# A change to a kernel

A Trainium2 kernel in raw Bass. Each change is traced through the code before it is run; then its result is given, and at the end why.

## The inputs

From the reference program:

~~~python
D_MODEL = 1024
BATCH = 1
SEQ = 256
DEPTH = 2
GRID_W = 64
CTX_LEN = 256
N_MIXERS = 2
N_MAMBA = (DEPTH + 1) // 2
N_HYENA = DEPTH // 2
DEEPNORM_ALPHA = (2 * DEPTH) ** 0.25
DEEPNORM_BETA = (8 * DEPTH) ** -0.25
LN_EPS = 1e-5
RMS_EPS = 1e-5
SSM_INNER = 2 * D_MODEL
SSM_HEAD_DIM = 64
SSM_HEADS = SSM_INNER // SSM_HEAD_DIM
SSM_GROUPS = 4
SSM_STATE = 128
SSM_CHUNK = 128
SSM_CONV = 3
SSM_CONV_DIM = SSM_INNER + 2 * SSM_GROUPS * SSM_STATE
SSM_IN_DIM = SSM_INNER + SSM_CONV_DIM + 2 * SSM_HEADS
HYENA_ORDER = 2
HYENA_SHORT = 3
HYENA_EMB = 33
HYENA_FF = 64
HYENA_INNER_MLPS = 2
HYENA_STEEP_DECAY = 0.3
HYENA_GENTLE_DECAY = 1.5
HYENA_TARGET = 1e-2
HYENA_NORM_EPS = 1e-6
PEER_HEADS = 8
PEER_NKEYS = 128
PEER_EXPERTS = PEER_NKEYS * PEER_NKEYS
PEER_DK = 256
PEER_TOPK = 16
PEER_BLOCK = 128
kernel_name = 'hybrid_ssd_hyena_peer_dit'
~~~

## The kernel

This version passes the check below. Parts that the changes do not touch are left out, as marked.

~~~python
import math
from contextlib import ExitStack
import concourse.bass as bass
from concourse import mybir
F32 = mybir.dt.float32
F32R = mybir.dt.float32r
U32 = mybir.dt.uint32
ACT = mybir.ActivationFunctionType
ALU = mybir.AluOpType
AX = mybir.AxisListType
P = 128
D = 1024
KD = D // P
T = 256
TT = T // P
GRID_W = 64
ROWS = T // GRID_W
# ... lines 18 to 20 left out
INNER = 2 * D
HEADS = 32
HD = 64
GROUPS = 4
HPG = HEADS // GROUPS
GW = HPG * HD
XBC_CT = (INNER + 2 * GROUPS * P) // P
# ... lines 28 to 44 stand in the diff
MASKED = 2.0 ** 100
TINY = 2.0 ** -120
WEIGH_FIRST = (16, 18, 20, 23)
ORDER = 2
HY_EPS = 1e-6
HY_FF = 64
HY_EMB = 33
PH = 8
NK = 128
TOPK = 16
HALVED = 5
BY_TILE = (2, 3)
NROW = 2 * PH
LAST_DOTS = 1
# ... lines 59 to 65 stand in the diff
HYENA_STAGED = (1, 2, 2, 3, 4, 5, 6, 7, 9, 10, 11, 11)
HELD_ROWS = 22
# ... lines 68 to 76 left out
V_CW, V_CB, V_NW = 0, 216, 240
V_HCW, V_HCB, V_HB, V_C, V_AB = 256, 328, 352, 368, 384
# ... lines 79 to 82 left out
C_ID, C_LE, C_GE, C_LT, C_GT, C_ONE, C_IOTA = range(7)
# ... lines 84 to 93 left out
    def use(self, key, bank):
        assert key not in self.where, key
        self.where[key] = (bank, self.count[bank], 0)
        self.count[bank] += 1
# ... lines 98 to 121 left out
        self.sem, self.n = sem, 0
# ... lines 123 to 126 left out
def build_program(nc, A, out):
    ctx = ExitStack()
    with ctx:
        build_in(nc, A, out, ctx)
def build_in(nc, A, out, ctx):
    sems = {}
    def sem(name):
        if name not in sems:
            sems[name] = ctx.enter_context(nc.semaphore(name))
# ... lines 136 to 153 stand in the diff
    banks = ctx.enter_context(nc.psum_tensor("bank", [P, 8, 512], F32))
    ps = [banks[:, b, :] for b in range(8)]
    ident = cst[:, C_ID, :]
    with ExitStack() as s:
        sums_later = sb(s, "sum_rows_later", [P, 4, 2 * T], F32R)
    with ExitStack() as s:
        hT = sb(s, "mixer_input_T", [P, KD, 2 * T])
        bcT = sb(s, "BC_T", [P, 8, T])
        work = sb(s, "conv_work_or_state2", [P, 4096])
        btok = sb(s, "B_tokens", [P, 4, GROUPS * P])
        dtb = sb(s, "dt_bias", [2 * HEADS, 1])
        aneg = sb(s, "a_log_rows", [P, 2 * HEADS])
        dskip = sb(s, "d_skip_rows", [P, HEADS])
        dt_t = sb(s, "dt", [P, 4, 2 * HEADS])
        a_t = sb(s, "a", [P, 4, 2 * HEADS])
# ... lines 169 to 175 stand in the diff
                hThi = sb(q, "mixer_input_T_hi", [P, KD, 2 * T], F32R)
                hTlo = sb(q, "mixer_input_T_lo", [P, KD, 2 * T], F32R)
                whi = [sb(q, f"weights_hi{j}", [P, KD, P], F32R) for j in range(2)]
                wlo = [sb(q, f"weights_lo{j}", [P, KD, P], F32R) for j in range(2)]
            with ExitStack() as q:
# ... lines 181 to 183 left out
                xw = [sb(q, f"x_weighted{j}", [P, INNER]) for j in range(2)]
                S1 = sb(q, "state_ctx", [P, 2, INNER])
        with ExitStack() as x:
            sb(x, "first_x_tokens", [P, 2, INNER])
            dtw_split = sb(x, "dt_weights_split", [P, KD, P], F32R)
        with ExitStack() as x:
            sb(x, "first_x_tokens_", [P, 2, INNER])
            out_w = [sb(x, f"out_weights{j}", [P, 2, D]) for j in range(2)]
            uT = sb(x, "output_input_T", [P, TT, INNER // P, P])
            out_w += [sb(x, f"out_weights{j}", [P, 2, D]) for j in range(2, 6)]
# ... lines 194 to 200 stand in the diff
    EM = [EM0, [btok[:, 2 * d:2 * d + 2, :].rearrange("p a b -> p (a b)").rearrange("p (h b) -> p h b", h=HPG) for d in range(2)]]
    cbm = hT[:, 6:8, 0:P]
# ... lines 203 to 206 left out
    step_floor, log_steps = (hT[:, 6 + j, 0:P] for j in range(2))
    one_or_pair = hT[:, 7, P:2 * P]
# ... lines 209 to 218 stand in the diff
    xc = [work[:, 3072 + j * 512:3072 + (j + 1) * 512] for j in range(2)]
    fv = hT[0:HY_FF, 4, 0:8]
    fw1 = hT[0:HY_EMB, 4, 64:128]
    fw2 = hT[0:HY_FF, 4, 128:256].rearrange("p (j b) -> p j b", j=2)
    feat = hT[0:HY_EMB, 5, 0:T]
    hid = hT[0:HY_FF, 0:4, 0:T]
# ... lines 225 to 230 stand in the diff
        prod = sb(s, "dot_products", [P, D])
        dg = [sb(s, f"weight_diagonal{j}", [P, P]) for j in range(DIAG)]
# ... lines 233 to 281 left out
        last = sb(s, f"hyena_weight_block{HYENA_RING - 1}", [P, 2048])
# ... lines 283 to 297 left out
    plan = BankPlan()
    full = [sem(f"bank{b}_full") for b in range(8)]
    read = [sem(f"bank{b}_read") for b in range(8)]
    def plan_peer(l):
# ... lines 302 to 334 left out
        if l == 0:
            for m in range(PIECES):
                for t in range(TT):
                    for side in range(2):
                        plan.use(("hflt", m, t, side), 4 + side)
# ... lines 340 to 356 stand in the diff
    plan.use("sums", 5)
# ... lines 358 to 414 left out
    weight_ring = Ring(wring, [sem(f"weight_block{s}_loaded") for s in range(RING)])
    query_rings = [Ring([w], [sem(f"query_block{b}_loaded")]) for b, w in ((4, late_scores), (5, fc), (6, silu_and_products))]
    hyena_ring = Ring(hring, [sem(f"hyena_weight_block{s}_loaded") for s in range(HYENA_RING)])
    def columns(name, b):
        return A[name][b].rearrange("p (k c) -> p k c", k=KD)
# ... lines 420 to 430 stand in the diff
    def stage(name, b0, aps, done, ring=weight_ring):
        for n, ap in enumerate(aps):
# ... lines 433 to 457 stand in the diff
    stage_ada(1, len(CONV_DOTS) // 2, FRONT_DOTS // 2)
# ... lines 459 to 466 left out
    staged = FRONT_DOTS // 2
    for i, b in enumerate(HYENA_BLOCKS):
        stage("hin", b, [columns("h_in_blocks", b)], lambda n: by_bank(("hu", n)), hyena_ring)
        stage_ada(1, staged, FRONT_DOTS // 2 + HYENA_STAGED[i], hyena_ring)
        staged = FRONT_DOTS // 2 + HYENA_STAGED[i]
# ... lines 472 to 482 left out
    def wait_read(eng, key, i=0):
        b, n = plan(key, i)
        eng.wait_ge(read[b], n + 1)
    def wait_full(eng, key, i=0):
        b, n = plan(key, i)
        eng.wait_ge(full[b], n + 1)
        return b
# ... lines 490 to 492 left out
        before = l * ((UNITS - 1 - slot) // UVR + 1)
# ... lines 494 to 505 left out
    def half_block(name, q):
        ring, n = place[name, q // 2]
        w = ring.buffers[ring.slot(n)[0]]
        return w[:, :].rearrange("p (k c) -> p k c", k=KD)[:, :, (q % 2) * P:(q % 2 + 1) * P]
    def block_in(eng, at):
        ring, n = at
        slot, loaded = ring.slot(n)
        eng.wait_ge(ring.loaded[slot], loaded)
        return ring.buffers[slot]
    def conv_tile(q):
        return CONV_TILES[q]
    def conv_tap(q, i, j):
        c = V_CW + (3 * i + j) * 24 + conv_tile(q)
        return vec[:, c:c + 1]
# ... lines 520 to 530 stand in the diff
                    sp.wait_ge(*ring.done[n - len(ring.buffers)])
                slot = ring.slot(n)[0]
                k = ring.blocks[n].shape[1]
                dst = ring.buffers[slot][:, :].rearrange("p (k c) -> p k c", k=k)
                sp.dma_start(dst, ring.blocks[n]).then_inc(ring.loaded[slot], 16)
        def at(*key):
            return place[key][1]
        def ln_rows(l, j):
            sp.wait_ge(sem("norms_applied"), TT * (2 * l + j))
            sp.dma_start(lnb[:, 0, :], A["ln_g"][l, j].partition_broadcast(P)).then_inc(sem("ln_rows_in"), 16)
            sp.dma_start(lnb[:, 1, :], A["ln_b"][l, j].partition_broadcast(P)).then_inc(sem("ln_rows_in"), 16)
        def ln_row(l):
# ... lines 543 to 569 stand in the diff
            (fv[:, 2:3], A["h_f_b2"][0, 1:2, :].rearrange("o f -> f o")), (fv[:, 3:4], A["h_freq"].rearrange("o f -> f o")),
            (fw1, A["h_f_w1"][0]), (fw2, A["h_f_w2"][0].rearrange("j a b -> a j b")), (feat, A["filter_features"]),
        ]:
            sp.dma_start(dst, src).then_inc(sem("filter_network_in"), 16)
# ... lines 574 to 580 stand in the diff
        wait_full(sp, ("S2", 1, GROUPS - 1))
        for b in (4, 5):
            sp.dma_start(out_w[b], rows("m_out_blocks", b)).then_inc(sem(f"out_weights{b}_in"), 16)
        wait_full(sp, ("yoff", 1, GROUPS - 1, 1))
        for b in (6, 7):
            sp.dma_start(out_w[b], rows("m_out_blocks", b)).then_inc(sem(f"out_weights{b}_in"), 16)
        weights(at("z", 1), at("z", 2) + 1)
        sp.wait_ge(sem("scan_mixed"), 1)
        for b in range(OUT_BLOCKS):
            if b < 4:
                sp.dma_start(out_w[b], rows("m_out_blocks", b)).then_inc(sem(f"out_weights{b}_in"), 16)
            if b + 3 < 8:
                weights(at("z", b + 2) + 1, at("z", b + 3) + 1)
        sp.dma_start(xres[:], A["x"].rearrange("o (t p) d -> p (o t) d", p=P)).then_inc(sem("x_in"), 16)
# ... lines 595 to 597 left out
        def keys(l):
            sp.dma_start(kT[:, :, :], A["p_keys_T"][l].rearrange("p (r k) -> p r k", r=NROW)).then_inc(sem("keys_in"), 16)
# ... lines 600 to 612 left out
        for h in range(2):
            src = columns("wq_blocks0", HALVED)
# ... lines 615 to 664 left out
    def _(pe):
        mm = nc.tensor.matmul
        def begin(key, i=0):
            b, n = plan(key, i)
            pe.wait_ge(read[b], n)
            return b
# ... lines 671 to 679 left out
        def gate_rows(l, j):
            pe.wait_ge(sem("gate_diagonals"), 2 * l + j + 1)
            diagonals = gdiag[:, :] if l else diagonal0[j]
            for h in range(2):
# ... lines 684 to 734 stand in the diff
            for n, terms in enumerate([
# ... lines 736 to 749 left out
        def conv_transposes(r):
            if r in CONV_WITH_CTX:
                n = CONV_WITH_CTX.index(r)
                pe.wait_ge(sem("conv_silu"), r + 1)
                b = begin(("xT", n))
# ... lines 755 to 780 stand in the diff
                j = 3 * d + n
# ... lines 782 to 1198 left out
    def _(pool):
# ... lines 1200 to 1204 left out
        def peer(l):
            for s_ in range(PSTEPS):
                for k in range(TOPK):
# ... lines 1208 to 1221 left out
                    pool.indirect_dma_start(uv[slot][:, :], None, A[f"p_uv{l}"],
                                            bass.IndirectOffsetOnAxis(ap=chosen[:, s_, k:k + 1], axis=0)).then_inc(uv_loaded[slot], 16)
# ... lines 1224 to 1233 stand in the diff
        peer(1)
    @block.scalar
    def _(act):
        f = nc.scalar.activation
# ... lines 1238 to 1284 stand in the diff
            act.wait_ge(sem("scan_rows_in"), 32)
            f(aneg[:], aneg[:], ACT.Exp)
# ... lines 1287 to 1289 left out
            f(dtw[:, 1, :], dtw[:, 1, :], ACT.Exp, scale=-1.0).then_inc(sem("dt_exp"), 1)
        def quad_rows():
            act.wait_ge(sem("scan_constants_in"), 32)
# ... lines 1293 to 1301 stand in the diff
                act.wait_ge(sem("dt_plus_one"), 1)
                f(dtw[:, 3, :], dtw[:, 2, :], ACT.Ln).then_inc(sem("dt_log"), 1)
            elif q == 13:
                b = wait_full(act, "decay")
                f(minus_sums.rearrange("p a h -> p (a h)"), ps[b][:, DC_IF2 * HEADS:(DC_IB3 + 1) * HEADS], ACT.Copy, scale=-1.0)
                f(dec[:, :, :].rearrange("p a b -> p (a b)"), ps[b][:, 0:12 * HEADS], ACT.Exp).then_inc(read[b], 1)
            elif q == 12:
# ... lines 1309 to 1311 left out
                f(a_twice, a_t[:, 2:4, :].rearrange("p c (d h) -> p (c d) h", d=2).unsqueeze(2).to_broadcast([P, 4, 2, HEADS]), ACT.Copy).then_inc(sem("a_twice"), 1)
            elif q == 16:
                copy_out("sums", sums, lambda b: b[0:2 * HEADS, :])
            elif q == XBC_CT:
                f(sums_hi, sums, ACT.Copy).then_inc(sem("sums_hi"), 1)
# ... lines 1317 to 1319 left out
            if q < XBC_CT:
                ct = conv_tile(q)
                c0 = 0 if q in CONV_WITH_CTX else T
                b = wait_full(act, ("xbc", q))
                if q >= 3:
# ... lines 1325 to 1332 stand in the diff
                dst = btok[:, :, (ct - INNER // P) * P:(ct - INNER // P + 1) * P] if ct >= INNER // P else xtok[:, :, ct * P:(ct + 1) * P]
                copy_out(("xT", n), dst, lambda b: b[:, :].rearrange("p (t c) -> p t c", t=4))
            r = q - 2
            if r >= 0:
                wait_read(act, ("xbc", r))
                ct = conv_tile(r)
# ... lines 1339 to 1384 left out
        def normed(g):
            for j in (2 * g, 2 * g + 1):
                b = wait_full(act, ("uT", j))
                for c in range(2):
                    ct = 2 * j + c
                    last = f(uT[:, :, ct, :], ps[b][:, c * T:(c + 1) * T].rearrange("p (t n) -> p t n", t=TT), ACT.Identity,
                             scale=vec[:, V_NW + ct:V_NW + ct + 1])
                last.then_inc(read[b], 1)
        for j in range(8):
# ... lines 1394 to 1396 left out
            if j % 2:
                act.wait_ge(sem("y_gated"), j + 1)
                for t in range(TT):
# ... lines 1400 to 1402 left out
                    f(lnt[:, t, :], yv[:, t, (j // 2) * GW:(j // 2 + 1) * GW], ACT.Square,
                      accum_out=ss[:, n:n + 1]).then_inc(sem("squares_summed"), 1)
# ... lines 1405 to 1569 left out
        def hyena_block(i):
            n = HYENA_BLOCKS[i]
            b = wait_full(act, ("hu", n))
            for c in range(2):
                ct = 2 * n + c
                f(hyena_u(ct), ps[b][:, c * T:(c + 1) * T], ACT.Identity, scale=vec[:, V_HCW + 24 + ct:V_HCW + 24 + ct + 1],
                  bias=vec[:, V_HCB + ct:V_HCB + ct + 1])
# ... lines 1577 to 1600 left out
    def _(dve):
        step = Chain(sem("vector_steps"))
        V = nc.vector
        tt, ts, stt = V.tensor_tensor, V.tensor_scalar, V.scalar_tensor_tensor
        def after(n):
            dve.wait_ge(step.sem, n)
# ... lines 1607 to 1618 stand in the diff
            elif (l, b) == (1, HELD_ROWS):
                dve.wait_ge(sem("held_rows_in"), 32)
# ... lines 1621 to 1634 stand in the diff
            o = V_AB + l * ADA_TILES + part * KD
            after(step(stt(ada[l][:, part, :], ada[l][:, part, :], 1.0 if part in (1, 4) else 0.0, vec[:, o:o + KD], ALU.add, ALU.add)))
        def fold_gain(l, pair):
            o = KD * (2 * l + pair - 1)
            shift, scale = ada[l][:, 3 * pair, :], ada[l][:, 3 * pair + 1, :]
# ... lines 1640 to 1642 left out
        def gate_diagonal(l, j):
            dve.wait_ge(sem("modulation_rows_used"), ada_dots_done[0])
            diagonals = gdiag[:, :] if l else diagonal0[j]
            if l and j:
                wait_full(dve, ("gate", 1, 0, 1))
            tt(diagonals.rearrange("p (k c) -> p k c", k=KD), ident.unsqueeze(1).to_broadcast([P, KD, P]),
               ada[l][:, GATES[j], :].unsqueeze(2).to_broadcast([P, KD, P]), ALU.mult).then_inc(sem("gate_diagonals"), 1)
        def modulate_tile(key, dsts, l, pair, t, banks_=(0, 1)):
            for j in banks_:
# ... lines 1652 to 1656 left out
                last.then_inc(read[b], 1)
# ... lines 1658 to 1661 left out
        def sine_argument(j):
            b = wait_full(dve, ("hid", j))
            ts(hid[:, 1, :], ps[b][0:HY_FF, 0:T], fv[:, j:j + 1], fv[:, 3:4], ALU.add, ALU.mult).then_inc(read[b], 1)
# ... lines 1665 to 1672 left out
            after(n)
# ... lines 1674 to 1711 stand in the diff
            b = wait_full(dve, "dt")
            V.tensor_copy(dtw[:, 0, :], ps[b][:, 0:256]).then_inc(read[b], 1)
        def step_plus_one():
            dve.wait_ge(sem("dt_exp"), 1)
            ts(dtw[:, 2, :], dtw[:, 1, :], 1.0, None, ALU.add).then_inc(sem("dt_plus_one"), 1)
# ... lines 1717 to 1736 left out
            dve.wait_ge(sem("mixer_input_lo"), KD)
# ... lines 1738 to 1755 left out
        def weigh(j):
# ... lines 1757 to 1765 left out
            tt(weighed[j % 3].rearrange("p (h d) -> p h d", h=HEADS), xtok[:, c, :].rearrange("p (h d) -> p h d", h=HEADS),
               bc(wst[:, j, :], HEADS, HD), ALU.mult).then_inc(sem("x_weighted"), 1)
# ... lines 1768 to 1774 left out
        def grid_tap(q, i, j):
# ... lines 1776 to 1778 left out
            r0, r1, c0, c1 = max(0, -di), ROWS - max(0, di), max(0, -dj), GRID_W - max(0, dj)
# ... lines 1780 to 1783 left out
            if (i, j) == (2, 2):
                last.then_inc(read[b], 1)
# ... lines 1786 to 1792 stand in the diff
            elif q == 14:
# ... lines 1794 to 2321 left out
        for part in (3, 4):
# ... lines 2323 to 2342 left out
    fi, c0 = im.copy(), re[:, :P].copy()
# ... lines 2344 to 2390 left out
def channel_columns(np, given):
    def columns(a):
        return a.reshape(-1, P)
    return np.ascontiguousarray(np.concatenate([columns(given[n]) for n in (
        "m_conv_w", "m_conv_b", "m_norm_w", "h_conv_w", "h_conv_b", "h_bias", "c", "c_ctx", "ada_b", "lag_times", "ln_g", "ln_b")]).T)
def column_blocks(np, w):
    return np.ascontiguousarray(w.reshape(KD, P, -1, BLK).transpose(2, 1, 0, 3)).reshape(-1, P, KD * BLK)
def row_blocks(np, w):
    return np.ascontiguousarray(w.reshape(-1, 2, P, w.shape[1]).transpose(0, 2, 1, 3)).reshape(-1, P, 2 * w.shape[1])
INPUTS = ["x", "c", "ctx", "c_ctx", "ada_w", "ada_b", "ln_g", "ln_b", "m_w_in", "m_conv_w", "m_conv_b", "m_a_log",
          "m_dt_bias", "m_d", "m_norm_w", "m_w_out", "h_w_in", "h_conv_w", "h_conv_b", "h_f_w1", "h_f_b1", "h_f_w2",
          "h_f_b2", "h_f_w3", "h_freq", "h_bias", "h_w_out", "p_wq", "p_k1", "p_k2", "p_u", "p_v"]
def kernel(**inputs):
# ... lines 2404 to 2408 left out
    given = {n: np.ascontiguousarray(inputs[n]) for n in INPUTS} | shape_constants(np)
    given["channel_vectors"] = channel_columns(np, given)
    tokens = np.concatenate([given.pop("ctx")[0], given["x"][0]], axis=0)
    given["tokens_T"] = np.ascontiguousarray(tokens.reshape(2 * T, KD, P).transpose(2, 1, 0)).reshape(P, KD * 2 * T)
    w = given["m_w_in"][0][:, INNER + XBC_CT * P:]
    given["dt_weights"] = np.ascontiguousarray(w.reshape(KD, P, 2 * HEADS).transpose(1, 0, 2)).reshape(P, KD * 2 * HEADS)
# ... lines 2415 to 2422 stand in the diff
    given["h_out_blocks"] = row_blocks(np, given["h_w_out"][0])
# ... lines 2424 to 2430 stand in the diff
        given[f"p_uv{l}"] = np.concatenate([u[l], v[l]], axis=1)
    keys = np.concatenate([given.pop("p_k1"), given.pop("p_k2")], axis=1)
    given["p_keys_T"] = np.ascontiguousarray(keys.transpose(0, 3, 1, 2)).reshape(DEPTH, P, NROW * NK)
    for name, a in given.items():
        arrays[f"in_{name}"] = a
        aps[name] = nc.dram_tensor(f"in_{name}", a.shape, mybir.dt.from_np(a.dtype), kind="ExternalInput").ap()
# ... lines 2437 to 2440 left out
~~~

## The check

Each version is built for the chip and then run in the instruction-level simulator with its race detector on. The run must end, and the outputs must be finite and agree with the reference within bounds. A version can fail by a data race, a semaphore race, a deadlock, NaN or inf, wrong values, a read of memory that it has not written, or a refusal by the build. The simulator fills memory that was never written with NaN and refuses most reads of bytes that still belong to an earlier tile.

## Change 1, to the kernel above

~~~diff
--- before.py
+++ after.py
@@ -28,17 +28,18 @@
 CTX_CT = XBC_CT - GROUPS
 GATES = (2, 5)
 PARTS = 6
-ADA_FIRST = (KD + 2, 0)
-FRONT_PARTS = 3
+ADA_FIRST = (2 * KD, 0)
 ADA_TILES = PARTS * KD
-FRONT_ROWS = 3
+FRONT_TILES = 4
+COL = 32
 Z_DOTS = (2,) * 8
 CONV_TILES = (16, 17, 18, 19, 0, 1, 2, 3, 4, 5, 6, 7, 20, 21, 8, 9, 10, 11, 12, 13, 14, 15, 22, 23)
 CONV_WITH_CTX = tuple(q for q, ct in enumerate(CONV_TILES) if ct < CTX_CT)
 OUT_BLOCKS = INNER // P // 2
 CONV_DOTS = tuple((1, m, q) for m, q in enumerate((1, 1, 2, 3, 4, 5, 6, 7, 13, 14, 15, 16, 17, 18)))
 FRONT_DOTS = len(CONV_DOTS) + KD
-HELD_GATE_ROWS = (FRONT_ROWS, FRONT_ROWS + 1)
+HELD_GATE_ROWS = (0, 1)
+SPLITS = 4
 DEFERRED = 2
 SCAN_DOTS = KD - 4
 BIG = 1.0e30
@@ -59,7 +60,7 @@
 BLK = 256
 RING = 4
 HYENA_RING = 5
-LO_BY_VECTOR = 2
+LO_BY_VECTOR = FRONT_TILES
 EARLY_BLOCKS = 2
 HYENA_BLOCKS = (8, 9, 10, 11, 0, 1, 2, 3, 4, 5, 6, 7)
 HYENA_DOTS = (2, 2, 2, 2, 3, 1, 2, 2, 3, 3, 0, 0)
@@ -136,18 +137,22 @@
         return sems[name]
     def sb(scope, name, shape, dt=F32):
         return scope.enter_context(nc.sbuf_tensor(name, shape, dt))
+    def weight_pair(j):
+        with ExitStack() as s:
+            return [sb(s, f"weights_{part}{j}", [P, KD, P], F32R)[:, :, :] for part in ("hi", "lo")]
+    split_pairs = [weight_pair(2)]
     spare_row = sb(ctx, "expert_rows_spare", [P, 2 * D])
     cst = sb(ctx, "constants", [P, 7, P])
     vec = sb(ctx, "channel_vectors", [P, V_COLS])
     xres = sb(ctx, "x_residual", [P, TT, D])
     wring = [sb(ctx, f"weight_block{s}", [P, 2048]) for s in range(RING)]
     lnb = sb(ctx, "ln_gain_bias", [P, 2, D])
+    split_pairs.append(weight_pair(3))
     gate = [sb(ctx, f"gate{j}", [P, D]) for j in range(2)]
-    s_col = sb(ctx, "silu_c_columns", [P, KD, 2])
     silu_and_products = sb(ctx, "silu_c_row_and_products", [P, 2 * D])
     s_row, dotj = (silu_and_products[:, j * D:(j + 1) * D] for j in range(2))
     ada = [sb(ctx, f"modulation_columns{l}", [P, PARTS, KD]) for l in range(DEPTH)]
-    ada_c = sb(ctx, "context_modulation_columns", [P, 2, KD])
+    front_mod = sb(ctx, "front_modulation", [P, KD, 2, 2])
     lnt = sb(ctx, "layer_norm_tmp", [P, 2, 512])
     small = sb(ctx, "layer_norm_small", [P, TT, 24])
     folded = sb(ctx, "folded_bias", [P, KD])
@@ -169,7 +174,7 @@
         dec = sb(s, "decays", [P, 12, HEADS])
         wst = sb(s, "state_weights", [P, 6, HEADS])
         ss = sb(s, "rms", [P, 24])
-        sb(s, "mixer_gap", [P, 64])
+        two_idents = sb(s, "two_identities", [P, 2 * HEADS])
         with ExitStack() as x:
             xtok = sb(x, "x_tokens", [P, 4, INNER])
             with ExitStack() as q:
@@ -194,7 +199,7 @@
     out_w = [bcT[:, :, :].rearrange("p a b -> p (a b)").rearrange("p (k c) -> p k c", k=2),
              btok[:, :, :].rearrange("p a b -> p (a b)").rearrange("p (k c) -> p k c", k=2)] + [w[:, :, :] for w in out_w]
     wdt = xtok[:, 1, 0:KD * 2 * HEADS].rearrange("p (k c) -> p k c", k=KD)
-    dtrow = xtok[0:2 * HEADS, 1, KD * 2 * HEADS:KD * 2 * HEADS + 2 * T]
+    dtrow = xtok[:, 1, KD * 2 * HEADS:KD * 2 * HEADS + 2 * T]
     dthi, dtlo = (dtw_split[:, :, c:c + 2 * HEADS] for c in (0, 2 * HEADS))
     dtw = lnb[:, :, :].rearrange("p a b -> p (a b)")[:, 0:1536].rearrange("p (n c) -> p n c", n=6)
     weighed = [lnb[:, :, :].rearrange("p a b -> p (a b)"), xw[0][:, :], xw[1][:, :]]
@@ -209,10 +214,12 @@
     a_twice = lnt[:, 0, 0:2 * P].rearrange("p (n s h) -> p n s h", n=4, s=2)
     sums, sums_rest = lnt[0:2 * HEADS, 0, :], lnt[:, 1, :]
     sums_hi = EM0[0][0:2 * HEADS, 0:4, :].rearrange("p a b -> p (a b)").bitcast(F32R)
-    front_rows = [w.rearrange("p (m c) -> p m c", m=2) for w in (xw[0][:, :], xw[1][:, :], xtok[:, 3, :])]
     ones_row = lnt[0:1, 0, 0:P]
-    front_parts = [gate[p // 2][0:2, (p % 2) * 512:(p % 2) * 512 + (512, 512, 256)[p]] for p in range(FRONT_PARTS)]
-    c_rows = [s_row[:, :], work[:, 3072:4096]]
+    s_col = lnt[:, 1, 0:KD * COL].rearrange("p (k c) -> p k c", k=KD)
+    front_sums = [lnt[:, j, 256:512] for j in range(2)]
+    front_bias = ss[:, 0:2 * KD].rearrange("p (n k) -> p n k", n=2)
+    group_sum = ss[:, 2 * KD:2 * KD + 2]
+    whi, wlo = zip(*((whi[j][:, :, :], wlo[j][:, :, :]) for j in range(2)), *split_pairs)
     zs = [work[:, j * 512:(j + 1) * 512] for j in range(2)]
     diagonal0 = [work[:, (1 + j) * D:(2 + j) * D] for j in range(2)]
     cacc = [work[:, j * 1024 + 512:j * 1024 + 1024] for j in range(3)]
@@ -225,6 +232,9 @@
     S2 = work[:, :].rearrange("p (a b) -> p a b", a=2)
     yv = xtok[:, 0:2, :]
     gate.append(sb(ctx, "gate2", [P, D]))
+    c_row = dotj[0:1, :]
+    front_rows = [wring[2][:, :], wring[3][:, :], xres[:, :, :].rearrange("p a b -> p (a b)"), lnb[:, :, :].rearrange("p a b -> p (a b)"),
+                  bcT[:, :, :].rearrange("p a b -> p (a b)"), btok[:, :, :].rearrange("p a b -> p (a b)"), work[:, 0:2048], work[:, 2048:4096]]
     with ExitStack() as s:
         tT = sb(s, "t_T", [P, KD, T])
         qT = [sb(s, f"q_T{j}", [P, 2, T]) for j in range(2)]
@@ -340,17 +350,15 @@
                 plan.use(("hnorm", m), 4)
                 for i in range(5):
                     plan.use(("hspec", m, i), 5 - i % 2)
-    for row in range(2):
-        for h in range(2):
-            plan.use(("c_row", row, h), 4 + 2 * row + h)
-    for p in range(FRONT_PARTS):
-        plan.use(("ada0", p), 1 + p)
-    for n in range(2):
-        plan.use(("ada0_columns", n), 4 + n)
-    plan.use("dt_rows", 5)
-    plan.use("dt", 4)
-    for ct in range(XBC_CT):
-        plan.use(("xbc", ct), ct % 4)
+    for h in range(2):
+        plan.use(("c_row", h), 6 + h)
+    for k in range(KD):
+        plan.use(("front_sums", k), 4 + k % 2)
+        plan.use(("front_columns", k), 6 + k % 2)
+    plan.use("dt_rows", 7)
+    plan.use("dt", 7)
+    for q in range(XBC_CT):
+        plan.use(("xbc", q), q if q < FRONT_TILES + 2 else (q - FRONT_TILES - 2) % 4)
     for n in range(CTX_CT):
         plan.use(("xT", n), 6 + n % 2)
     plan.use("decay", 4)
@@ -420,11 +428,6 @@
     def rows(name, b):
         return A[name][b].rearrange("p (k c) -> p k c", k=2)
     place = {}
-    w_used = sem("weight_blocks_used")
-    used = [0]
-    def by_count():
-        used[0] += 1
-        return w_used, used[0]
     def by_bank(key):
         b, n = plan(key)
         return full[b], n + 1
@@ -433,25 +436,25 @@
             place[name, b0 + n] = ring.add(ap, done(b0 + n))
     def lo_made(q):
         return (sem("first_weights_lo"), q + 1) if q < LO_BY_VECTOR else (sem("weights_lo"), q + 1 - LO_BY_VECTOR)
-    ada_dots = [4 * FRONT_ROWS]
+    ada_dots = [0]
     def stage_ada(l, b0, b1, ring=weight_ring):
         for b in range(b0, b1):
             ada_dots[0] += 2
             place[f"ada{l}_rows", b] = ring.add(rows(f"ada_rows{l}", b), (sem("modulation_rows_used"), ada_dots[0]))
-    stage("ada0", 0, [A["ada_shift"][n].rearrange("p (k c) -> p k c", k=4) for n in range(4)] + [columns("ada_scale", 0)],
-          lambda n: by_bank(("ada0", n // 2)) if n in (1, 3, 4) else by_count())
     for n in range(XBC_CT // 2):
         stage("xbc", n, [columns("m_in_blocks", INNER // BLK + CONV_TILES[2 * n] // 2)], lambda n: lo_made(2 * n + 1))
+        if n == 1:
+            stage("front", 0, [columns("ada_front", k) for k in range(2)], lambda k: by_bank(("front_sums", k)))
         if 1 <= n < 5:
             stage_ada(1, n - 1, n)
         if 6 <= n < 9:
             stage_ada(1, n - 2, n - 1)
-    stage_ada(0, FRONT_ROWS + 2, FRONT_ROWS + 4)
+    stage_ada(0, 2, 4)
     ada_dots[0] += 4
-    staged = FRONT_ROWS + 4
+    staged = 4
     for b in range(8):
         stage("z", b, [columns("m_in_blocks", b)], lambda n: by_bank(("z", n)))
-        upto = FRONT_ROWS + 4 + sum(Z_DOTS[:b + 1]) // 2
+        upto = 4 + sum(Z_DOTS[:b + 1]) // 2
         stage_ada(0, staged, upto)
         staged = upto
     stage_ada(0, staged, staged + 4)
@@ -520,11 +523,9 @@
     block = ctx.enter_context(nc.Block())
     @block.sync
     def _(sp):
-        for row, name in enumerate(("c", "c_ctx")):
-            src = A["c"] if row == 0 else A["c_ctx"].unsqueeze(0)
-            sp.dma_start(lnb[0:1, row, :], src).then_inc(sem(f"c_row{row}_in"), 16)
-            if row == 0:
-                sp.dma_start(vec[:], A["channel_vectors"]).then_inc(sem("vectors_in"), 16)
+        sp.dma_start(vec[:], A["channel_vectors"]).then_inc(sem("vectors_in"), 16)
+        sp.dma_start(c_row, A["c"]).then_inc(sem("c_row_in"), 16)
+        sp.dma_start(cst[:, C_ID, :], A["constants"][:, 0:P]).then_inc(sem("identity_in"), 16)
         def weights(n0, n1, ring=weight_ring):
             for n in range(n0, n1):
                 if n >= len(ring.buffers):
@@ -543,27 +544,21 @@
             sp.wait_ge(sem("norms_applied"), TT * (2 * l + 1))
             sp.dma_start(lnb[0:1, 0, :], A["ln_g"][l, 1:2, :]).then_inc(sem("ln_row_in"), 16)
             sp.dma_start(lnb[0:1, 1, :], A["ln_b"][l, 1:2, :]).then_inc(sem("ln_row_in"), 16)
-        def front(b):
-            sp.dma_start(front_rows[b], rows("ada_rows0", b)).then_inc(sem(f"front_rows{b}_in"), 16)
-        def tokens(n):
-            k = slice(2 * n, 2 * n + 2)
-            sp.dma_start(hT[:, k, :], A["tokens_T"].rearrange("p (k t) -> p k t", k=KD)[:, k, :]).then_inc(sem(f"tokens{n}_in"), 16)
-        front(0)
-        sp.dma_start(cst[:, C_ID, :], A["constants"][:, 0:P]).then_inc(sem("identity_in"), 16)
-        weights(0, 2)
-        front(1)
-        weights(2, 4)
-        front(2)
-        weights(4, 6)
-        for n in range(4):
-            tokens(n)
+        for k in range(KD):
+            if k < 2:
+                weights(at("front", k), at("front", k) + 1)
+            else:
+                sp.dma_start(front_rows[k], A["ada_front"][k]).then_inc(sem(f"front_rows{k}_in"), 16)
+            sp.dma_start(hT[:, k, :], A["tokens_T"][:, k * 2 * T:(k + 1) * 2 * T]).then_inc(sem(f"tokens{k}_in"), 16)
+            if k < FRONT_TILES // 2:
+                weights(at("xbc", k), at("xbc", k) + 1)
         sp.dma_start(wdt, A["dt_weights"].rearrange("p (k c) -> p k c", k=KD)).then_inc(sem("dt_weights_in"), 16)
         sp.dma_start(dtb[:], A["m_dt_bias"].rearrange("o a b -> (a b) o")).then_inc(sem("dt_in"), 16)
-        weights(6, 7)
+        weights(4, 7)
         sp.dma_start(cst[:, 1:7, :], A["constants"][:, P:7 * P].rearrange("p (a b) -> p a b", a=6)).then_inc(sem("constants_in"), 16)
         sp.dma_start(aneg[:], A["m_a_log"].rearrange("o a b -> (o a b)").partition_broadcast(P)).then_inc(sem("scan_rows_in"), 16)
         sp.dma_start(dskip[:], A["m_d"].rearrange("o b -> (o b)").partition_broadcast(P)).then_inc(sem("scan_rows_in"), 16)
-        weights(7, at("ada0_rows", FRONT_ROWS + 2))
+        weights(7, at("ada0_rows", 2))
         sp.wait_ge(sem("mixer_input_lo"), KD)
         for dst, src in [
             (fv[:, 0:1], A["h_f_b1"].rearrange("o f -> f o")), (fv[:, 1:2], A["h_f_b2"][0, 0:1, :].rearrange("o f -> f o")),
@@ -574,7 +569,7 @@
         sp.dma_start(one_or_pair, A["scan_constants"][:, 0:P]).then_inc(sem("scan_constants_in"), 16)
         sp.dma_start(sums_rest[2 * HEADS:P, :], A["scan_constants"][2 * HEADS:P, P:]).then_inc(sem("scan_constants_in"), 16)
         sp.dma_start(xres[:], rows("ada_rows0", HELD_GATE_ROWS[1])).then_inc(sem("held_gate_rows1_in"), 16)
-        weights(at("ada0_rows", FRONT_ROWS + 2), at("z", 0))
+        weights(at("ada0_rows", 2), at("z", 0))
         sp.wait_ge(sem("x_weighted_first_used"), 2)
         sp.dma_start(lnb[:], rows("ada_rows0", HELD_GATE_ROWS[0])).then_inc(sem("held_gate_rows0_in"), 16)
         weights(at("z", 0), at("z", 1))
@@ -684,51 +679,68 @@
                 b = begin(("gate", l, j, h))
                 mm(ps[b][:, :], cst[:, C_ONE, :], diagonals[:, h * 512:(h + 1) * 512], start=True, stop=True).then_inc(full[b], 1)
         pe.wait_ge(sem("ones_row_set"), 1)
-        for row in range(2):
-            pe.wait_ge(sem("silu_c_rows"), row + 1)
-            for h in range(2):
-                b = begin(("c_row", row, h))
-                mm(ps[b][:, :], ones_row, lnb[0:1, row, h * 512:(h + 1) * 512], start=True, stop=True).then_inc(full[b], 1)
-        def front_columns(p):
-            wait_read(pe, ("ada0", p))
-            n = p // 2
-            b = begin(("ada0_columns", n)) if p % 2 == 0 else plan(("ada0_columns", n))[0]
-            for j in range(front_parts[p].shape[1] // P):
-                o = 2 * (4 * (p % 2) + j)
-                last = nc.tensor.transpose(ps[b][:, o:o + 2], front_parts[p][:, j * P:(j + 1) * P], ident[0:2, 0:2])
-            if p:
+        pe.wait_ge(sem("silu_c_row"), 1)
+        for h in range(2):
+            b = begin(("c_row", h))
+            mm(ps[b][:, :], ones_row, c_row[:, h * 512:(h + 1) * 512], start=True, stop=True).then_inc(full[b], 1)
+        def front_products(k):
+            if k < 2:
+                block_in(pe, place["front", k])
+            else:
+                pe.wait_ge(sem(f"front_rows{k}_in"), 16)
+            b = begin(("front_sums", k))
+            for j in range(KD):
+                g = slice(COL * (j % 4), COL * (j % 4 + 1))
+                last = mm(ps[b][g, 0:2 * P], s_col[:, j, :], front_rows[k][:, j * 2 * P:(j + 1) * 2 * P], start=(j < 4), stop=(j >= 4))
+            last.then_inc(full[b], 1)
+        def front_columns(k):
+            wait_read(pe, ("front_sums", k))
+            b = begin(("front_columns", k))
+            for n in range(2):
+                last = mm(ps[b][:, 2 * n:2 * n + 2], front_sums[k % 2][:, n * P:(n + 1) * P], group_sum, start=True, stop=True)
+            last.then_inc(full[b], 1)
+        def input_products(q, k):
+            c0 = 0 if q in CONV_WITH_CTX else T
+            b = begin(("xbc", q)) if k == 0 else plan(("xbc", q))[0]
+            for n, (lhs, rhs) in enumerate(((whi, hThi), (whi, hTlo), (wlo, hThi))):
+                last = mm(ps[b][:, c0:2 * T], lhs[q % SPLITS][:, k, :], rhs[:, k, c0:2 * T], start=(k + n == 0), stop=(k == KD - 1 and n == 2))
+            if k == KD - 1:
                 last.then_inc(full[b], 1)
+        def front_tiles(tiles, k):
+            pe.wait_ge(sem("mixer_input_lo"), k + 1)
+            for q in tiles:
+                if k == 0:
+                    pe.wait_ge(*lo_made(q))
+                input_products(q, k)
         pe.wait_ge(sem("silu_c"), 1)
-        pe.wait_ge(sem("identity_in"), 16)
-        for p in range(FRONT_PARTS):
-            b = begin(("ada0", p))
-            n = front_parts[p].shape[1]
-            for k in range(KD):
-                w = block_in(pe, place["ada0", 2 * p + (k // 4 if p < 2 else 0)])
-                j = k % 4 if p < 2 else k
-                last = mm(ps[b][0:2, 0:n], s_col[:, k, :], w[:, j * n:(j + 1) * n], start=(k == 0), stop=(k == KD - 1))
-                if k == 3:
-                    if p < 2:
-                        last.then_inc(w_used, 1)
-                    if p:
-                        front_columns(p - 1)
-            last.then_inc(full[b], 1)
-        front_columns(FRONT_PARTS - 1)
+        pe.wait_ge(sem("group_sum_set"), 1)
+        for k in range(KD):
+            front_products(k)
+            if k >= 1:
+                front_tiles((0, 1), k - 1)
+            front_columns(k)
+            if 2 <= k <= 4:
+                front_tiles((2, 3), k - 2)
+            if k >= 4:
+                front_tiles((2, 3), k - 1)
+        front_tiles((0, 1), KD - 1)
+        front_tiles((2, 3), KD - 1)
         def step_rows():
             pe.wait_ge(sem("dt_weights_lo"), 1)
             b = begin("dt_rows")
             for k in range(KD):
-                for n, (lhs, rhs) in enumerate(((dthi, hThi), (dthi, hTlo), (dtlo, hThi))):
-                    last = mm(ps[b][0:2 * HEADS, :], lhs[:, k, :], rhs[:, k, :], start=(k + n == 0), stop=(k == KD - 1 and n == 2))
+                for n, rhs in enumerate((hThi, hTlo)):
+                    last = mm(ps[b][:, :], dtw_split[:, k, :], rhs[:, k, :], start=(k + n == 0), stop=(k == KD - 1 and n == 1))
             last.then_inc(full[b], 1)
         def step_columns():
-            pe.wait_ge(sem("constants_in"), 16)
+            pe.wait_ge(sem("two_identities_set"), 1)
             wait_read(pe, "dt_rows")
             b = begin("dt")
             for t in range(4):
-                last = nc.tensor.transpose(ps[b][:, t * 64:(t + 1) * 64], dtrow[:, t * P:(t + 1) * P], ident[0:2 * HEADS, 0:2 * HEADS])
+                last = mm(ps[b][:, t * 64:(t + 1) * 64], dtrow[:, t * P:(t + 1) * P], two_idents[:, :], start=True, stop=True)
             last.then_inc(full[b], 1)
         def decay_sums():
+            pe.wait_ge(sem("constants_in"), 16)
             pe.wait_ge(sem("a_ready"), 1)
             b = begin("decay")
             F, B = slice(0, HEADS), slice(HEADS, 2 * HEADS)
@@ -755,26 +767,21 @@
                 for t in range(4):
                     last = nc.tensor.transpose(ps[b][:, t * P:(t + 1) * P], xc[n % 2][:, t * P:(t + 1) * P], ident)
                 last.then_inc(full[b], 1)
-        for q in range(XBC_CT):
+        step_rows()
+        for q in range(FRONT_TILES, XBC_CT):
             pe.wait_ge(*lo_made(q))
-            b = begin(("xbc", q))
-            c0 = 0 if q in CONV_WITH_CTX else T
             for k in range(KD):
-                if q == 0:
-                    pe.wait_ge(sem("mixer_input_lo"), k + 1)
-                for n, (lhs, rhs) in enumerate(((whi, hThi), (whi, hTlo), (wlo, hThi))):
-                    last = mm(ps[b][:, c0:2 * T], lhs[q % 2][:, k, :], rhs[:, k, c0:2 * T], start=(k + n == 0), stop=(k == KD - 1 and n == 2))
-            last.then_inc(full[b], 1)
-            if q == 1:
-                step_rows()
-            elif q == 3:
+                input_products(q, k)
+            if q == FRONT_TILES:
                 step_columns()
             elif q == 12:
                 decay_sums()
             elif q == 14:
                 running_sums()
-            conv_transposes(q - 3)
-        conv_transposes(XBC_CT - 3)
+            if q >= FRONT_TILES + 2:
+                conv_transposes(q - FRONT_TILES - 2)
+        for r in range(XBC_CT - FRONT_TILES - 2, XBC_CT - 2):
+            conv_transposes(r)
         for d in range(2):
             chunks = (0, 1, 2) if d == 0 else (1, 0, 3)
             for n, c in enumerate(chunks):
@@ -1224,10 +1231,11 @@
             for k in range(TOPK - HALF_ROWS, TOPK):
                 half_rows(l, k, 1, sem(f"expert_values{k - TOPK + HALF_ROWS}_loaded"))
         pool.memset(ones_row, 1.0).then_inc(sem("ones_row_set"), 1)
+        pool.memset(s_col, 0.0).then_inc(sem("silu_c_cleared"), 1)
         for q in range(LO_BY_VECTOR, XBC_CT):
             pool.wait_ge(sem("weights_hi"), q + 1)
-            wait_full(pool, ("xbc", q - 2))
-            pool.tensor_tensor(wlo[q % 2][:, :, :], half_block("xbc", q), whi[q % 2][:, :, :].bitcast(F32), ALU.subtract).then_inc(sem("weights_lo"), 1)
+            wait_full(pool, ("xbc", q - SPLITS))
+            pool.tensor_tensor(wlo[q % SPLITS], half_block("xbc", q), whi[q % SPLITS].bitcast(F32), ALU.subtract).then_inc(sem("weights_lo"), 1)
         peer(0)
         phase_end(pool, 1)
         wait_full(pool, ("hout", 3))
@@ -1238,47 +1246,36 @@
         def copy_out(key, out_, in_=None, func=ACT.Copy, **kw):
             b = wait_full(act, key)
             f(out_, ps[b][:, :] if in_ is None else in_(ps[b]), func, **kw).then_inc(read[b], 1)
-        def silu_row(row):
-            act.wait_ge(sem(f"c_row{row}_in"), 16)
-            f(lnb[0:1, row, :], lnb[0:1, row, :], ACT.Silu).then_inc(sem("silu_c_rows"), 1)
-        silu_row(0)
         act.wait_ge(sem("vectors_in"), 16)
-        f(s_col[:, :, :], vec[:, V_C:V_C + 2 * KD].rearrange("p (j k) -> p k j", j=2), ACT.Silu).then_inc(sem("silu_c"), 1)
-        silu_row(1)
-        for row in range(2):
-            for h in range(2):
-                copy_out(("c_row", row, h), c_rows[row][:, h * 512:(h + 1) * 512])
-        def front_copy(p):
-            copy_out(("ada0", p), front_parts[p], lambda b: b[0:2, 0:front_parts[p].shape[1]])
-        front_copy(0)
-        front_copy(1)
+        act.wait_ge(sem("silu_c_cleared"), 1)
+        f(s_col[:, :, 0:2], vec[:, V_C:V_C + 2 * KD].rearrange("p (j k) -> p k j", j=2), ACT.Silu).then_inc(sem("silu_c"), 1)
+        act.wait_ge(sem("c_row_in"), 16)
+        f(c_row, c_row, ACT.Silu).then_inc(sem("silu_c_row"), 1)
+        for h in range(2):
+            copy_out(("c_row", h), s_row[:, h * 512:(h + 1) * 512])
         def sine(j):
             act.wait_ge(sem("sine_argument"), j + 1)
             f(hid[:, 0, :], hid[:, 3, :], ACT.Sin).then_inc(sem("sine"), 1)
         def gate_copy(l, j):
             for h in range(2):
                 copy_out(("gate", l, j, h), gate[j + l * j][:, h * 512:(h + 1) * 512])
-        def weights_hi(name, hi, q, used):
-            j = len(hi)
-            block_in(act, place[name, q // 2])
-            if q >= j:
-                used(q - j)
-            f(hi[q % j][:, :, :], half_block(name, q), ACT.Copy).then_inc(sem("weights_hi"), 1)
-        def xbc_used(q):
-            wait_full(act, ("xbc", q))
-        weights_hi("xbc", whi, 0, xbc_used)
-        front_copy(2)
-        act.wait_ge(sem("context_columns"), 3)
-        for k in range(KD + 2):
-            if k < KD and k % 2 == 0:
-                act.wait_ge(sem(f"tokens{k // 2}_in"), 16)
-            if k < KD:
-                f(hT[:, k, 0:T], hT[:, k, 0:T], ACT.Identity, scale=ada_c[:, 1, k:k + 1], bias=ada_c[:, 0, k:k + 1]).then_inc(sem("context_modulated"), 1)
-            if k >= 2:
-                act.wait_ge(sem("context_modulated"), k - 1)
-                act.wait_ge(sem("latent_modulated"), k - 1)
-                f(hThi[:, k - 2, :], hT[:, k - 2, :], ACT.Copy).then_inc(sem("mixer_input_hi"), 1)
-        weights_hi("xbc", whi, 1, xbc_used)
+        def weights_hi(q):
+            block_in(act, place["xbc", q // 2])
+            if q >= SPLITS:
+                wait_full(act, ("xbc", q - SPLITS))
+            f(whi[q % SPLITS], half_block("xbc", q), ACT.Copy).then_inc(sem("weights_hi"), 1)
+        def front_split(k):
+            act.wait_ge(sem("latent_modulated"), k + 1)
+            act.wait_ge(sem("context_modulated"), k + 1)
+            f(hThi[:, k, :], hT[:, k, :], ACT.Copy).then_inc(sem("mixer_input_hi"), 1)
+        for k in range(KD):
+            copy_out(("front_sums", k), front_sums[k % 2], lambda b: b[:, 0:2 * P])
+            act.wait_ge(sem(f"tokens{k}_in"), 16)
+            act.wait_ge(sem("front_modulation"), k + 1)
+            f(hT[:, k, 0:T], hT[:, k, 0:T], ACT.Identity, scale=front_mod[:, k, 1, 1:2], bias=front_mod[:, k, 0, 1:2]).then_inc(sem("context_modulated"), 1)
+            front_split(k)
+            for q in range(2 * k, min(2 * k + 2, FRONT_TILES)):
+                weights_hi(q)
         act.wait_ge(sem("dt_weights_in"), 16)
         f(dthi, wdt, ACT.Copy).then_inc(sem("dt_weights_hi"), 1)
         def step_exponential():
@@ -1293,9 +1290,11 @@
             for n in range(2 * GROUPS):
                 f(quad[:, n, :], one_or_pair, ACT.Copy, scale=cst[:, C_IOTA, I_QUAD + n:I_QUAD + n + 1])
         for q in range(XBC_CT + 2):
-            if q == 2:
+            if q == 1:
                 act.wait_ge(sem("dt_in"), 16)
-                copy_out("dt_rows", dtrow, lambda b: b[0:2 * HEADS, :], ACT.Identity, bias=dtb[:, 0:1])
+                b = wait_full(act, "dt_rows")
+                f(dtrow[0:2 * HEADS, :], ps[b][0:2 * HEADS, :], ACT.Identity, bias=dtb[:, 0:1])
+                f(dtrow[2 * HEADS:P, :], ps[b][2 * HEADS:P, :], ACT.Copy).then_inc(read[b], 1)
             elif q == 5:
                 step_exponential()
             elif q == 8:
@@ -1325,8 +1324,8 @@
                     act.wait_ge(sem("conv_silu"), q - 2)
                 f(cacc[q % 3][:, c0:2 * T], ps[b][:, c0:2 * T], ACT.Identity, scale=conv_tap(q, 1, 1),
                   bias=vec[:, V_CB + ct:V_CB + ct + 1]).then_inc(sem("centre_tap"), 1)
-                if q + 2 < XBC_CT:
-                    weights_hi("xbc", whi, q + 2, xbc_used)
+                if q + SPLITS < XBC_CT:
+                    weights_hi(q + SPLITS)
             r = q - 3
             if r in CONV_WITH_CTX:
                 n, ct = CONV_WITH_CTX.index(r), conv_tile(r)
@@ -1607,12 +1606,9 @@
         def bc(ap, n, width):
             return ap.unsqueeze(2).to_broadcast([P, n, width])
         ada_dots_done = [0]
-        def modulation_dot(l, m, row=0):
+        def modulation_dot(l, m):
             b, half_ = divmod(m - ADA_FIRST[l], 2)
-            if l == 0 and b < FRONT_ROWS:
-                dve.wait_ge(sem(f"front_rows{b}_in"), 16)
-                weights_ = front_rows[b][:, half_, :]
-            elif l == 0 and b in HELD_GATE_ROWS:
+            if l == 0 and b in HELD_GATE_ROWS:
                 j = HELD_GATE_ROWS.index(b)
                 dve.wait_ge(sem(f"held_gate_rows{j}_in"), 16)
                 weights_ = held_gate_rows[j][:, half_, :]
@@ -1621,14 +1617,13 @@
                 weights_ = held_rows[half_]
             else:
                 weights_ = block_in(dve, place[f"ada{l}_rows", b])[:, half_ * D:(half_ + 1) * D]
-            if ada_dots_done[0] in (0, 2):
-                for h in range(2):
-                    wait_read(dve, ("c_row", row, h))
             if ada_dots_done[0]:
                 dve.wait_ge(sem("modulation_rows_used"), ada_dots_done[0])
-            o = ada_c if row else ada[l]
-            stt(dotj[:, :], weights_, 1.0, c_rows[row], ALU.mult, ALU.mult,
-                accum_out=o[:, m // KD, m % KD:m % KD + 1]).then_inc(sem("modulation_rows_used"), 1)
+            else:
+                for h in range(2):
+                    wait_read(dve, ("c_row", h))
+            stt(dotj[:, :], weights_, 1.0, s_row, ALU.mult, ALU.mult,
+                accum_out=ada[l][:, m // KD, m % KD:m % KD + 1]).then_inc(sem("modulation_rows_used"), 1)
             ada_dots_done[0] += 1
         def modulation_bias(l, part):
             dve.wait_ge(sem("modulation_rows_used"), ada_dots_done[0])
@@ -1674,38 +1669,24 @@
             ts(hid[:, 3, :], hid[:, 1, :], 3.1415925, -3.1415925, ALU.min, ALU.max).then_inc(sem("sine_argument"), 1)
         def weights_lo(q):
             dve.wait_ge(sem("weights_hi"), q + 1)
-            tt(wlo[q][:, :, :], half_block("xbc", q), whi[q][:, :, :].bitcast(F32), ALU.subtract).then_inc(sem("first_weights_lo"), 1)
+            tt(wlo[q], half_block("xbc", q), whi[q].bitcast(F32), ALU.subtract).then_inc(sem("first_weights_lo"), 1)
         dve.wait_ge(sem("vectors_in"), 16)
-        for b in range(FRONT_ROWS):
-            for row in range(2):
-                for m in range(ADA_FIRST[0] + 2 * b, ADA_FIRST[0] + 2 * b + 2):
-                    modulation_dot(0, m, row)
-        weights_lo(0)
-        e = ADA_FIRST[0] - KD
-        bias = vec[:, V_AB:V_AB + 2 * KD].rearrange("p (n k) -> p n k", n=2)
-        b = wait_full(dve, ("ada0_columns", 0))
-        both = ps[b][:, 0:2 * KD].rearrange("p (k j) -> p k j", j=2)
-        tt(ada_c[:, 0, :], both[:, :, 1], bias[:, 0, :], ALU.add).then_inc(sem("context_columns"), 1)
-        tt(ada[0][:, 0, :], both[:, :, 0], bias[:, 0, :], ALU.add).then_inc(read[b], 1)
-        dve.wait_ge(sem("modulation_rows_used"), ada_dots_done[0])
-        stt(ada_c[:, 1, e:KD], ada_c[:, 1, e:KD], 1.0, bias[:, 1, e:KD], ALU.add, ALU.add).then_inc(sem("context_columns"), 1)
-        n = step(stt(ada[0][:, 1, e:KD], ada[0][:, 1, e:KD], 1.0, bias[:, 1, e:KD], ALU.add, ALU.add))
-        b = wait_full(dve, ("ada0_columns", 1))
-        both = ps[b][:, 0:2 * e].rearrange("p (k j) -> p k j", j=2)
-        stt(ada_c[:, 1, 0:e], both[:, :, 1], 1.0, bias[:, 1, 0:e], ALU.add, ALU.add).then_inc(sem("context_columns"), 1)
-        stt(ada[0][:, 1, 0:e], both[:, :, 0], 1.0, bias[:, 1, 0:e], ALU.add, ALU.add).then_inc(read[b], 1)
-        for c in range(2):
-            wait_read(dve, ("ada0_columns", c))
+        n = step(ts(front_bias[:, 0, :], vec[:, V_AB:V_AB + KD], 0.0, None, ALU.add))
+        n = step(ts(front_bias[:, 1, :], vec[:, V_AB + KD:V_AB + 2 * KD], 1.0, None, ALU.add))
+        dve.wait_ge(sem("identity_in"), 16)
+        V.tensor_reduce(group_sum, ident.rearrange("p (g c) -> p c g", g=4)[:, 0:2, :], AX.X, ALU.add).then_inc(sem("group_sum_set"), 1)
+        tt(two_idents[:, :], ident[:, 0:2 * HEADS], ident[:, 2 * HEADS:P], ALU.add).then_inc(sem("two_identities_set"), 1)
         after(n)
-        for k in range(KD + 3):
-            if k < KD and k % 2 == 0:
-                dve.wait_ge(sem(f"tokens{k // 2}_in"), 16)
-            if k < KD:
-                ts(hT[:, k, T:2 * T], hT[:, k, T:2 * T], ada[0][:, 1, k:k + 1], ada[0][:, 0, k:k + 1], ALU.mult, ALU.add).then_inc(sem("latent_modulated"), 1)
-            if k >= 3:
-                dve.wait_ge(sem("mixer_input_hi"), k - 2)
-                tt(hTlo[:, k - 3, :], hT[:, k - 3, :], hThi[:, k - 3, :].bitcast(F32), ALU.subtract).then_inc(sem("mixer_input_lo"), 1)
-        weights_lo(1)
+        for k in range(KD):
+            b = wait_full(dve, ("front_columns", k))
+            tt(front_mod[:, k, :, :], ps[b][:, 0:4].rearrange("p (n j) -> p n j", n=2), front_bias[:, :, k:k + 1].to_broadcast([P, 2, 2]), ALU.add).then_inc(sem("front_modulation"), 1)
+            dve.wait_ge(sem("front_modulation"), k + 1)
+            dve.wait_ge(sem(f"tokens{k}_in"), 16)
+            ts(hT[:, k, T:2 * T], hT[:, k, T:2 * T], front_mod[:, k, 1, 0:1], front_mod[:, k, 0, 0:1], ALU.mult, ALU.add).then_inc(sem("latent_modulated"), 1)
+            dve.wait_ge(sem("mixer_input_hi"), k + 1)
+            tt(hTlo[:, k, :], hT[:, k, :], hThi[:, k, :].bitcast(F32), ALU.subtract).then_inc(sem("mixer_input_lo"), 1)
+            for q in range(2 * k, min(2 * k + 2, FRONT_TILES)):
+                weights_lo(q)
         dve.wait_ge(sem("dt_weights_hi"), 1)
         tt(dtlo, wdt, dthi.bitcast(F32), ALU.subtract).then_inc(sem("dt_weights_lo"), 1)
         def step_copy():
@@ -1786,7 +1767,7 @@
             else:
                 chain[q] = step(last)
         for q in range(XBC_CT):
-            if q == 4:
+            if q == 3:
                 step_copy()
             elif q == 6:
                 step_plus_one()
@@ -2415,8 +2396,7 @@
     for l in range(DEPTH):
         given[f"ada_rows{l}"] = row_blocks(np, given["ada_w"][l].T[ADA_FIRST[l] * P:])
         given[f"wq_blocks{l}"] = column_blocks(np, given["p_wq"][l])
-    given["ada_shift"] = np.ascontiguousarray(given["ada_w"][0][:, 0:D].reshape(2, 4, P, 2, 512).transpose(3, 0, 2, 1, 4)).reshape(4, P, 4 * 512)
-    given["ada_scale"] = column_blocks(np, given["ada_w"][0][:, D:ADA_FIRST[0] * P])
+    given["ada_front"] = np.ascontiguousarray(given["ada_w"][0][:, 0:2 * D].reshape(KD, P, 2, KD, P).transpose(3, 1, 0, 2, 4)).reshape(KD, P, KD * 2 * P)
     given["m_in_blocks"] = column_blocks(np, given["m_w_in"][0][:, 0:INNER + XBC_CT * P])
     given["m_out_blocks"] = row_blocks(np, given["m_w_out"][0])
     given["h_in_blocks"] = column_blocks(np, given["h_w_in"][0])
@@ -2424,7 +2404,7 @@
     given["filter_weights"] = np.ascontiguousarray(
         given.pop("h_f_w3")[0].reshape(HY_FF, ORDER, 2, 2, 512).transpose(3, 1, 2, 0, 4)).reshape(PIECES, P, 512)
     for name in ("m_conv_w", "m_conv_b", "m_norm_w", "h_conv_w", "h_conv_b", "h_bias", "ada_b", "lag_times",
-                 "ada_w", "p_wq", "m_w_in", "m_w_out", "h_w_in", "h_w_out"):
+                 "ada_w", "p_wq", "m_w_in", "m_w_out", "h_w_in", "h_w_out", "c_ctx"):
         given.pop(name)
     u, v = given.pop("p_u"), given.pop("p_v")
     for l in range(DEPTH):
~~~

### Trace

1. Hunks in order.
   - Constants: `ADA_FIRST=(16,0)`, `FRONT_TILES=4`, `COL=32`, `SPLITS=4`, `HELD_GATE_ROWS=(0,1)`, `LO_BY_VECTOR=4`.
   - Buffers: weight pairs 2 and 3 alias `spare_row` and `gate0/1`; `front_mod` and `two_idents` are new; `s_col`, `front_sums`, `front_bias`, `group_sum` lie in `lnt` and `ss`; `front_rows` has eight entries; `c_row` is in `dotj`.
   - Bank plan: c_row 6/7, front_sums 4/5, front_columns 6/7, dt_rows and dt 7, xbc 0..5 and then modulo 4.
   - Ring: two "front" blocks after xbc 1; modulation counts restart at 0.
   - SP: loads interleaved over k.
   - PE: front products, first four tiles per k, wider dt products, transposes moved from `q - 3` to `q - FRONT_TILES - 2`.
   - Pool: memset of `s_col`; lo splits modulo 4.
   - ACT: front loop, dt_rows copy at q 1, splits four ahead.
   - DVE: front loop, `step_copy` at q 3.
   - Host: `ada_front` packing, `c_ctx` dropped.

2. Are the aliases the right size? A pair is 2 x 8 x 128 x 4 = 8192 bytes. `spare_row` is 2048 x 4 = 8192 and the two gates are 2 x 4096. The starred `zip` yields four hi views and then four lo views. Later users of `spare_row` are partly left out, so that lifetime is not settled by print.

3. Does `s_col` collide with its neighbours? It takes `lnt[:,1,0:256]`, `front_sums` take `lnt[:,0/1,256:512]`, and `ones_row` is `lnt[0:1,0,0:128]`. These are disjoint. The zero columns come from the Pool memset, and ACT waits for `silu_c_cleared` before writing columns 0:2. PE waits for `silu_c`.

4. Do the four column groups accumulate correctly? For k=0, j=0..3 start on partitions 0, 32, 64 and 96, and j=4..7 add. The Trainium skill's PSUM page scopes a first-matmul clear to the bank and the quadrants written, so no group clears another. `group_sum[p,c]` is 1 where p mod 32 equals c. Each [128,2] product therefore sums the four groups for c and c_ctx. Two starts in one front_columns bank use columns 0:2 and 2:4 without accumulation, so the data stay.

5. Do the host layouts match? `ada_front[k]` is partition, j, part n, column: slice j*256 holds shift and scale columns of tile k. `front_bias` adds 0 to shift and 1 to scale, and `front_mod[:,k,n,row]` is read as such. This closes.

6. dt path: `dtw_split[:,k,:]` puts hi rows in 0..63 and lo rows in 64..127. The bias goes to the lower half only, and `two_idents` folds both halves. ACT increments `read` after the second copy, and PE waits through `wait_read(pe, "dt_rows")`. Values agree.

7. Ring: indices are xbc0=0, xbc1=1, front 2 and 3, ada1_0=4, xbc2=5, ada1_1=6, xbc3=7. Loading index 5 waits for `first_weights_lo` 4 through `lo_made(3)`; index 6 waits for front_sums 0 full. Both are made in the front. Index 18 (xbc9) comes behind index 17, which waits for DVE dots at q 14. ACT asks for it in trip 14, after issuing `centre_tap` 14, so DVE can get there. `c_row` is overwritten in `dotj` only after `wait_read` of both c_row keys.

8. Front order: can PE stall on its own later work? `front_columns(k)` needs the ACT copy of front_sums k, then DVE makes `front_modulation`, and ACT and DVE make tile k. `front_tiles((0,1), k-1)` comes after `front_products(k)` and needs only k-1. Tiles 2 and 3 run k=0,1,2, then 3..6, then 7; lo 2 and 3 come in DVE trip 1, which needs front_columns 1, issued before `front_tiles((2,3), 0)` at k=2. No cycle here.

9. Now the moved transposes. PE at loop q issues products q, its extra step, and then `conv_transposes(q - 6)`. ACT at trip q runs its extra step first, then the centre tap, `weights_hi(q + SPLITS)`, `copy_out(("xT", n)...)` for r = q-3, and then the silu for r = q-2. First trip with a copy: ACT q=3, r=0, needs PE loop 6. Its splits reach q=6 from ACT trip 2, and bank 0 is free once xbc 0 is read. It proceeds. General trip: ACT q needs PE loop q+3, whose split was issued in trip q-1. By these waits alone the shift is live.

10. Do the extra steps fit the shift? PE has `elif q == 12: decay_sums()` before `conv_transposes(6)`. ACT trip 9 copies r=6, so `a_ready` must come before DVE needs centre tap 10. The line that makes `a_ready` is left out, so this place stays open.

11. PE has `elif q == 14: running_sums()`, followed by `if q >= FRONT_TILES + 2: conv_transposes(q - FRONT_TILES - 2)`, which is r=8. On ACT, `a_twice` is written under `elif q == 12`, with `.then_inc(sem("a_twice"), 1)`. Which ACT trip needs transposes of r=8? Trip 11, since r = 11-3 = 8. Tile 8 is ct 4, below CTX_CT=20, so it is in `CONV_WITH_CTX` and `copy_out(("xT", 8), ...)` really waits for `full`. ACT therefore cannot reach trip 12 until PE passes `running_sums`.

12. Does `running_sums` need `a_twice`? Its body is left out. The printed facts: `a_twice` is [P, 4, 2, HEADS], or 64 columns for each of four sums. "sums" is copied as `b[0:2 * HEADS, :]`, 64 rows by 512, in trip 16. `a_twice` has its own semaphore, and a 64-column stationary operand gives exactly those 64 rows. Its consumer is the running sum product, so PE waits for `a_twice` there.

13. Could anything break the ring of waits? In the old order PE loop 14 held back `conv_transposes(11)`, needed in ACT trip 14, after trip 12 had made `a_twice`. Now PE loop 14 holds back r=8, needed in trip 11. Both queues execute in order, and trip 11 has no alternative path. PE waits for ACT trip 12, and ACT trip 11 waits for PE.

14. Weighing: the front arithmetic, layouts and bank groups hold. Step 10 leaves a possible earlier cycle of the same kind. The cycle in steps 11 to 13 holds on every schedule, given the natural body of `running_sums`. The forecast is a hang in the convolution loop, with the unseen `spare_row` users as a lesser risk.

Verdict before the run: it deadlocks (chance of passing: 8 in 100).

### Result

The version deadlocked.

~~~text
DeadlockException: Deadlock detected!
simulate(): machine quiescent with 15 timeline(s) still parked — deadlock:
  Core 0: ACT waits for DVE, DVE waits for PE, PE waits for ACT.
  Core 0: ACT is stuck at I-7007 (Activation, kernel.py:1275): front_modulation (Sem224) is 2 and must be >= 3. DVE I-9875 (TensorTensor, kernel.py:1682) would add 1, but DVE is stuck at it; 5 more instructions would add to it.
  Core 0: DVE is stuck at I-9875 (TensorTensor, kernel.py:1682): bank6_full (Sem106) is 2 and must be >= 3. PE I-406 (Matmult, kernel.py:700) would add 1, but comes 1 instruction after I-405, where PE is stuck; 44 more instructions would add to it.
  Core 0: PE is stuck at I-405 (Matmult, kernel.py:700): bank6_read (Sem114) is 1 and must be >= 2. ACT I-7082 (Activation, kernel.py:1248) would add 1, but comes 47 instructions after I-7007, where ACT is stuck; 41 more instructions would add to it.
  Core 0: PL is stuck at I-4813 (EventSemaphore, just before kernel.py:1238): weights_hi (Sem222) is 4 and must be >= 5. ACT I-7057 (Activation, kernel.py:1266) would add 1, but comes 31 instructions after I-7007, where ACT is stuck; 19 more instructions would add to it.
  Core 0: SP
~~~

## Why change 1 failed

Another version passed the same check. Against the failing version:

~~~diff
--- before.py
+++ after.py
@@ -45,6 +45,7 @@
 BIG = 1.0e30
 MASKED = 2.0 ** 100
 TINY = 2.0 ** -120
+TRANSPOSED_AFTER = {4: (), 5: (0,), 6: (1,), 7: (2,), 8: (3,), 9: (4,), 10: (5, 6)}
 WEIGH_FIRST = (16, 18, 20, 23)
 ORDER = 2
 HY_EPS = 1e-6
@@ -774,13 +775,13 @@
                 input_products(q, k)
             if q == FRONT_TILES:
                 step_columns()
-            elif q == 12:
+            elif q == 13:
                 decay_sums()
-            elif q == 14:
+            elif q == 15:
                 running_sums()
-            if q >= FRONT_TILES + 2:
-                conv_transposes(q - FRONT_TILES - 2)
-        for r in range(XBC_CT - FRONT_TILES - 2, XBC_CT - 2):
+            for r in TRANSPOSED_AFTER.get(q, (q - 4,)):
+                conv_transposes(r)
+        for r in range(XBC_CT - 4, XBC_CT - 2):
             conv_transposes(r)
         for d in range(2):
             chunks = (0, 1, 2) if d == 0 else (1, 0, 3)
@@ -1271,7 +1272,7 @@
         for k in range(KD):
             copy_out(("front_sums", k), front_sums[k % 2], lambda b: b[:, 0:2 * P])
             act.wait_ge(sem(f"tokens{k}_in"), 16)
-            act.wait_ge(sem("front_modulation"), k + 1)
+            wait_read(act, ("front_columns", k))
             f(hT[:, k, 0:T], hT[:, k, 0:T], ACT.Identity, scale=front_mod[:, k, 1, 1:2], bias=front_mod[:, k, 0, 1:2]).then_inc(sem("context_modulated"), 1)
             front_split(k)
             for q in range(2 * k, min(2 * k + 2, FRONT_TILES)):
@@ -1679,8 +1680,8 @@
         after(n)
         for k in range(KD):
             b = wait_full(dve, ("front_columns", k))
-            tt(front_mod[:, k, :, :], ps[b][:, 0:4].rearrange("p (n j) -> p n j", n=2), front_bias[:, :, k:k + 1].to_broadcast([P, 2, 2]), ALU.add).then_inc(sem("front_modulation"), 1)
-            dve.wait_ge(sem("front_modulation"), k + 1)
+            tt(front_mod[:, k, :, :], ps[b][:, 0:4].rearrange("p (n j) -> p n j", n=2), front_bias[:, :, k:k + 1].to_broadcast([P, 2, 2]), ALU.add).then_inc(read[b], 1)
+            wait_read(dve, ("front_columns", k))
             dve.wait_ge(sem(f"tokens{k}_in"), 16)
             ts(hT[:, k, T:2 * T], hT[:, k, T:2 * T], front_mod[:, k, 1, 0:1], front_mod[:, k, 0, 0:1], ALU.mult, ALU.add).then_inc(sem("latent_modulated"), 1)
             dve.wait_ge(sem("mixer_input_hi"), k + 1)
~~~

The front loop never returns the PSUM banks of its `front_columns` keys. `begin` makes PE wait until `read[b]` reaches the number of earlier uses. Bank 6 is used by `("c_row", 0)`, then `("front_columns", 0)`, then `("front_columns", 2)`, so the third use needs `bank6_read` >= 2. The c_row copy supplies 1. The only reader of front_columns is the DVE `tt(front_mod[:, k, :, :], ...)`, and it ends in `.then_inc(sem("front_modulation"), 1)`, with nothing on `read[b]`.

At k=2 PE therefore stops at I-405 with `bank6_read` 1. `bank6_full` stays 2, so DVE stops at I-9875. `front_modulation` stays 2, so ACT stops at I-7007, before the later copy I-7082 that would add to `bank6_read`. Pool follows.

The repair puts `.then_inc(read[b], 1)` on that `tt`. Both waits on `front_modulation` become `wait_read` of the same key, which still orders ACT and DVE after the write of `front_mod`. This cures the fault. In the earlier passing kernel the last reader of each `ada0_columns` bank carried `.then_inc(read[b], 1)`.

The rule comes from the code and the message. A chip would hang too (not run): the same waits are in the program, and the Trainium skill's page on debugging hangs lists unsatisfiable semaphore waits as a cause.

The trace in hindsight. The outcome was reached by a wrong cause. Step 8 decided it falsely with "No cycle here": it noted that DVE makes `front_modulation`, but never counted `read` for bank 6, which is 1 where k=2 needs 2. Step 14 is false in "a hang in the convolution loop": PE stopped in `front_columns(2)`, before that loop.

The ring of steps 11 to 13 is a likely second deadlock, not run; step 12 guesses the left-out body of `running_sums`. The passing version lacks it: `conv_transposes(8)` now follows loop 12, ahead of `running_sums` at 15. Step 10's doubt about `a_ready` rests on left-out lines, and the result settles neither. Step 2's doubt about `spare_row` rests on left-out lines as well.

To carry over. When a change gives PSUM banks new keys under a count of reads, list every use of each bank in order, and for each key find the reader's increment of `read[b]` before the next `begin` on that bank. A private semaphore on the reader does not free the bank.
